# A change to a kernel

A Trainium2 kernel in Tile. Each change is traced through the code before it is run; then its result is given, and at the end why.

## The inputs

From the reference program:

~~~python
D_MODEL = 1024
BATCH = 1
SEQ = 1024
DEPTH = 1
DEC_BATCH = 8
DEC_SEQ = 8
PAST_LEN = 2048
PAGE_SIZE = 128
N_HEADS = 8
QK_NOPE = 64
QK_ROPE = 32
V_DIM = 64
Q_LORA = 256
KV_LORA = 256
MLA_WIDTH = N_HEADS * V_DIM
ATTN_SCALE = 1.0 / math.sqrt(QK_NOPE + QK_ROPE)
ROPE_BASE = 10000.0
Q_BLOCK = 128
LRU_WIDTH = 512
LRU_BLOCKS = 8
LRU_BLOCK = LRU_WIDTH // LRU_BLOCKS
CONV_W = 4
LRU_C = 8.0
EPS = 1e-6
IN_WIDTHS = (Q_LORA, KV_LORA, QK_ROPE, MLA_WIDTH, LRU_WIDTH, LRU_WIDTH, D_MODEL, D_MODEL)
IN_COLS = sum(IN_WIDTHS)
kernel_name = 'hybrid_mla_rglru_decode_step'
~~~

The reference program's inputs, by name, type and shape:

~~~text
x_prompt: float32 [1, 1024, 1024]
x_sample: float32 [8, 8, 1024]
c_prompt: float32 [1, 1024]
c_sample: float32 [8, 1024]
cache_ckv: float32 [1, 160, 128, 256]
cache_kpe: float32 [1, 160, 128, 32]
state_conv: float32 [1, 8, 3, 512]
state_lru: float32 [1, 8, 512]
page_table: int32 [8, 16]
ada_w: float32 [1, 1024, 3072]
ada_b: float32 [1, 3072]
norm_w: float32 [1, 1024]
w_in: float32 [1, 1024, 4128]
q_norm_w: float32 [1, 256]
kv_norm_w: float32 [1, 256]
w_uq: float32 [1, 256, 8, 96]
w_uk: float32 [1, 256, 8, 64]
w_uv: float32 [1, 256, 8, 64]
conv_w: float32 [1, 4, 512]
conv_b: float32 [1, 512]
lru_wa: float32 [1, 8, 64, 64]
lru_ba: float32 [1, 512]
lru_wx: float32 [1, 8, 64, 64]
lru_bx: float32 [1, 512]
lru_lambda: float32 [1, 512]
w_oa: float32 [1, 512, 1024]
w_ob: float32 [1, 512, 1024]
w_out: float32 [1, 1024, 1024]
final_norm_w: float32 [1024]
~~~

## The kernel

This version passes the check below. Parts that the changes do not touch are left out, as marked.

~~~python
import math
from contextlib import ExitStack
import concourse.bass as bass
import concourse.tile as tile
from concourse import bass_utils, mybir
from concourse._compat import with_exitstack
from concourse.masks import make_identity
F32 = mybir.dt.float32
F32R = mybir.dt.float32r
BF16 = mybir.dt.bfloat16
I32 = mybir.dt.int32
AF = mybir.ActivationFunctionType
OP = mybir.AluOpType
AX = mybir.AxisListType
PSUM = bass.MemoryType.PSUM
P = 128
D = 1024
NP = 1024
NB, NT = 8, 8
NS = NB * NT
N = NP + NS
KC = D // P
H = 8
PAGES = 16
EPS = 1e-6
SCALE = 1.0 / math.sqrt(96.0)
NEG = -1e30
GRP = [(0, 364), (364, 362), (726, 362)]
NU = 3 + NP + NB * 11
NC = NU - 3
CGRP = [(0, 372), (372, 370), (742, 370)]
V_BSH, V_BSC, V_NW, V_QW, V_CW, V_CB, V_BA, V_BX, V_LAM, V_H0, V_ST = 0, 8, 16, 24, 26, 42, 46, 50, 54, 58, 90
V_ALL = V_ST + 4 * 24
C_SEL, C_SELP, C_SELS, C_SELF, C_SUB, C_ALL = 0, 16, 144, 272, 400, 401
@with_exitstack
def trunk_step(ctx: ExitStack, tc: tile.TileContext, a, o):
    nc = tc.nc
    V, S, G, T = nc.vector, nc.scalar, nc.gpsimd, nc.tensor
    def f(ap):
        return ap.bitcast(F32)
    def split(hi, lo, src):
        S.copy(hi, src)
        V.tensor_tensor(lo, src, f(hi), OP.subtract)
    def mm3(out, lhs, rhs, start, stop):
        T.matmul(out, lhs[0], rhs[0], start=start, stop=False)
        T.matmul(out, lhs[0], rhs[1], start=False, stop=False)
        T.matmul(out, lhs[1], rhs[0], start=False, stop=stop)
    def pool(stack, name, bufs=1, **kw):
        return stack.enter_context(tc.tile_pool(name=name, bufs=bufs, reuse_waits="tile", **kw))
    const = pool(ctx, "const")
    state = pool(ctx, "state", 4)
    dram = ctx.enter_context(tc.tile_pool(name="dram", bufs=1, space=bass.MemoryType.DRAM))
    g_dram = dram.tile([20, P, N], F32, name="g_dram")
    vec = const.tile([P, V_ALL], F32, name="vec")
    cst = const.tile([P, C_ALL], F32, name="cst")
    sgs = const.tile([P, D], F32, name="sgs")
# ... lines 57 to 60 left out
    ident = const.tile([P, P], F32, name="ident")
    make_identity(nc, ident)
    ident_b = const.tile([P, P], BF16, name="ident_b")
    V.tensor_copy(ident_b, ident)
    ident_r = const.tile([P, P], F32R, name="ident_r")
    V.tensor_copy(ident_r, ident)
    ones = const.tile([P, P], F32, name="ones")
    V.memset(ones, 1.0)
    mneg = const.tile([P, P], BF16, name="mneg")
    V.memset(mneg, 0.0)
    G.affine_select(mneg, mneg, pattern=[[-1, P]], compare_op=OP.is_ge, fill=NEG, base=0, channel_multiplier=1)
    nhalf = const.tile([P, 1], F32, name="nhalf")
    V.memset(nhalf, -0.5)
    epst = const.tile([P, 1], F32, name="epst")
    V.memset(epst, EPS)
    rk = const.tile([P, 9, 64], F32, name="rk")
    kvw = const.tile([P, 256], F32, name="kvw")
    kpn = const.tile([P, 8, 64], F32, name="kpn")
    ats = const.tile([P, 4, NS], F32, name="ats")
    def rms_pow(out, ss, width, tmp):
        n = out.shape[0]
        G.tensor_scalar(tmp, ss, 1.0 / width, EPS, OP.mult, OP.add)
        G.tensor_tensor(out, tmp, nhalf[:n], OP.pow)
    L = [state.tile([P, NU], F32, name=f"L{c}", tag="L") for c in range(4)]
    with ExitStack() as px_:
        hp = pool(px_, "hp", side="right")
        wp = pool(px_, "wp", 2, side="right")
        hh = [hp.tile([P, N], F32R, name=f"hh{k}") for k in range(KC)]
        hl = [hp.tile([P, N], F32R, name=f"hl{k}") for k in range(KC)]
        def weights(src):
            whi = wp.tile([P, KC, P], F32R, name="whi")
            wlo = wp.tile([P, KC, P], F32R, name="wlo")
            for j in range(2):
                raw = wp.tile([P, KC // 2, P], F32, name="wraw", bufs=3)
                nc.sync.dma_start(raw, src[:, 4 * j:4 * j + 4])
                split(whi[:, 4 * j:4 * j + 4], wlo[:, 4 * j:4 * j + 4], raw)
            return whi, wlo
        def u_evac(c, ps, g):
            s, n = GRP[g]
            m = min(n, NP - s)
            S.copy(L[c][:, 3 + s:3 + s + m], ps[:, :m])
            if m < n:
                S.copy(L[c][:, 3 + NP:].rearrange("p (b t) -> p b t", b=NB)[:, :, 3:],
                       ps[:, m:n].rearrange("p (b t) -> p b t", b=NB))
        with ExitStack() as pb:
# ... lines 106 to 108 left out
            sc = p1.tile([P, KC, 32], F32, name="sc", bufs=1)
            S.activation(sc, cT, AF.Sigmoid)
            V.tensor_tensor(sc, sc, cT, OP.mult)
            bsc1 = p1.tile([P, 8], F32, name="bsc1", bufs=1)
            V.tensor_scalar(bsc1, vec[:, V_BSC:V_BSC + 8], 1.0, None, OP.add)
            aff = p1.tile([P, KC, 2, 16], F32, name="aff", bufs=1)
            def ada(src):
                aw = p1.tile([P, KC, 256], F32, name="aw")
                nc.sync.dma_start(aw, src)
                ps = px.tile([P, 256], F32, name="pada", tag="px")
                for j in range(KC):
                    t = j % 4
                    T.matmul(ps[32 * t:32 * t + 32, :], sc[:, j, :], aw[:, j, :], start=j < 4, stop=j >= 4)
                return ps
            xs = []
            for i in range(9):
                n = P if i < 8 else NS
                x = p1.tile([P, D], F32, name=f"x{i}", bufs=1)
                nc.scalar.dma_start(x[:n], a["xp"][i * P:(i + 1) * P] if i < 8 else a["xs"])
                sq = p1.tile([P, D], F32, name="sq", bufs=1)
                st = p1.tile([P, 4], F32, name="st", bufs=4)
# ... lines 130 to 134 left out
            pu = [[pj.tile([P, 512], F32, name=f"pu{c}{g}", tag="pj") for g in range(3)] for c in range(2)]
            for k in range(KC):
# ... lines 137 to 139 left out
                sa = p1.tile([P, 256], F32, name="sa")
                S.copy(sa, pa_)
                pt_ = px.tile([P, 2, 16], F32, name="padt", tag="px")
# ... lines 143 to 147 left out
                h = p1.tile([P, N], F32, name="h", bufs=1)
                for j in range(3):
                    n = 512 if j < 2 else NS
                    pt_ = px.tile([P, 512], F32, name="pxt", tag="px")
                    for i in range(4 if j < 2 else 1):
                        m = P if j < 2 else NS
                        T.transpose(pt_[:, i * P:i * P + m], xs[4 * j + i][:m, k * P:(k + 1) * P], ident[:m, :m])
                    hs = h[:, j * 512:j * 512 + n]
                    if j == 0:
                        V.tensor_scalar(hs, pt_, aff[:, k, 1, 0:1], aff[:, k, 0, 0:1], OP.mult, OP.add)
                    elif j == 1:
                        S.activation(hs, pt_, AF.Identity, bias=aff[:, k, 0, 0:1], scale=aff[:, k, 1, 0:1])
                    else:
                        h3 = hs.rearrange("p (b t) -> p b t", b=NB)
                        V.tensor_tensor(h3, pt_[:, :n].rearrange("p (b t) -> p b t", b=NB),
# ... lines 163 to 179 left out
        def bank(name, dtype=F32, shape=(P, 512)):
            return pc.tile(list(shape), dtype, name=name, tag="pc")
        def project(ct, groups=GRP):
            w = weights(a["w_in"][ct])
            for g, (s, n) in enumerate(groups):
                ps = pj.tile([P, 512], F32, name="pj", tag="pj")
                for k in range(KC):
                    mm3(ps[:, :n], [x[:, k, :] for x in w], [hh[k][:, s:s + n], hl[k][:, s:s + n]],
                        k == 0, k == KC - 1)
                yield g, s, n, ps
        with ExitStack() as pd:
            cc = pool(pd, "cc")
            smask = cc.tile([P, NB, 64], BF16, name="smask")
            nc.gpsimd.dma_start(smask, a["smask"])
            isel = cc.tile([P, P], BF16, name="isel")
# ... lines 195 to 198 left out
            pt = cc.tile([P, NB], I32, name="pt")
            nc.sync.dma_start(pt, a["pt"])
            idx = cc.tile([P, 5, NB], I32, name="idx")
# ... lines 202 to 204 left out
            cnew = cc.tile([NS, 512], F32R, name="cnew")
            knew = cc.tile([NS, 64], F32R, name="knew")
            ctn = cc.tile([P, 2, 2, NS], F32R, name="ctn")
            ktn = cc.tile([P, NS], F32R, name="ktn")
            V.memset(f(ktn[64:128]), 0.0)
            qa = cc.tile([P, 2, H, NS], F32, name="qa")
            qr = cc.tile([P, H, NS], F32, name="qr")
            ol = cc.tile([P, 2, H, NS], F32, name="ol")
            def kv_finish(i, m, ps, tmp_pool):
                tk = slice(i * P, i * P + m)
                sq = tmp_pool.tile([P, 256], F32, name="kvsq")
                st = tmp_pool.tile([P, 4], F32, name="kst", bufs=2)
                S.activation(sq[:m], ps[:m, :256], AF.Square, accum_out=st[:m, 0:1])
                rms_pow(st[:m, 2:3], st[:m, 0:1], 256, st[:m, 1:2])
                ck = tmp_pool.tile([P, 256], F32, name="ck", bufs=3)
                kn = kpn[:, i, :] if i < 8 else tmp_pool.tile([P, 64], F32, name="kn")
                V.scalar_tensor_tensor(ck[:m], ps[:m, :256], st[:m, 2:3], kvw[:m], OP.mult, OP.mult)
                kp = tmp_pool.tile([P, 64], F32, name="kp", bufs=2)
# ... lines 223 to 231 left out
            with ExitStack() as pq:
# ... lines 233 to 235 left out
                for k in range(KC):
                    raw = kq.tile([P, 576], F32, name="kqr", bufs=2)
                    nc.sync.dma_start(raw, a["w_kvq"][k])
                    w = [kq.tile([P, 576], F32R, name=f"kq{x}{k}") for x in "hl"]
# ... lines 240 to 256 left out
                sq = kq.tile([P, 256], F32, name="kvsq")
                st = kq.tile([P, 4], F32, name="kst", bufs=2)
# ... lines 259 to 262 left out
                qln = [kq.tile([P, 2, NS], F32R, name=f"qln{x}") for x in "hl"]
# ... lines 264 to 268 left out
                qta = kq.tile([NS, H, P], F32, name="qta")
                qtb = kq.tile([NS, H, P], F32, name="qtb")
                cos, sin = [rk[:NS, 8, 32 * j:32 * j + 32].rearrange("p r -> p () r").to_broadcast((NS, 4, 32))
                            for j in range(2)]
                for q in range(2):
                    hs = slice(4 * q, 4 * q + 4)
                    wq = [kq.tile([P, 4, 2, P], F32R, name=f"wq{x}") for x in "hl"]
                    for h in range(4):
                        raw = kq.tile([P, 2, P], F32, name="kqr", bufs=2)
# ... lines 278 to 282 left out
                    t1 = kq.tile([NS, 2, 4, 32], F32, name="qt1")
# ... lines 284 to 290 left out
                qn = [kq.tile([P, H, NS], F32R, name=f"qn{x}") for x in "hl"]
# ... lines 292 to 299 left out
                for j in range(2):
                    wk = [kq.tile([P, H, P], F32R, name=f"wk{x}", tag=f"wq{x}") for x in "hl"]
                    for q in range(2):
                        raw = kq.tile([P, 4, P], F32, name="kqr", bufs=2)
# ... lines 304 to 309 left out
            with ExitStack() as pq:
                p2 = pool(pq, "p2")
                lam = vec[:, V_LAM:V_LAM + 4]
                sp = p2.tile([P, 8], F32, name="sp")
                sw = p2.tile([P, 6, 4], F32, name="sw")
# ... lines 315 to 329 left out
                for c in range(4):
                    U = L[c]
# ... lines 332 to 335 left out
                    cv = p2.tile([P, 9, 3], F32, name="cv", bufs=2)
# ... lines 337 to 340 left out
                    uc = p2.tile([P, NU], F32, name="uc", bufs=2)
# ... lines 342 to 345 left out
                    for q in range(2):
                        raw = p2.tile([P, P], F32, name="gwr", bufs=2)
                        nc.sync.dma_start(raw, a["gate_w"][q, c])
                        w = [p2.tile([P, P], F32R, name=f"gw{x}", bufs=4) for x in "hl"]
                        split(w[0], w[1], raw)
                        gw.append(w)
                    r = p2.tile([P, NU], F32, name="r", bufs=2)
                    gi = p2.tile([P, NU], F32, name="gi", bufs=2)
                    for s, n in CGRP:
                        uh = p2.tile([P, 372], F32R, name="uh", bufs=2)
                        ul = p2.tile([P, 372], F32R, name="ul", bufs=2)
# ... lines 357 to 372 left out
                    lo_ = p2.tile([P, 9], F32, name="lo", bufs=2)
# ... lines 374 to 376 left out
                    for g, s, n, ps in project(4 + c):
                        sg = p2.tile([P, 364], F32, name="sg", bufs=4)
# ... lines 379 to 386 left out
            with ExitStack() as pq:
                p4 = pool(pq, "p4")
                qp = [p4.tile([P, 2, 2, H, NT], F32R, name=f"qp{i}") for i in range(2)]
# ... lines 390 to 394 left out
                KEY = (0, 2, 1, 3)
                flat = lambda x: x.rearrange("p i h t -> p (i h t)")
                for b in range(NB):
                    bt = lambda x: x.rearrange("p h (b t) -> p b h t", b=NB)[:, b]
                    qab = p4.tile([P, 2, 2, H, NT], F32R, name="qab", bufs=2)
# ... lines 400 to 405 left out
                    kr = p4.tile([P, 16, 32], F32, name="kr", bufs=2)
                    nc.gpsimd.indirect_dma_start(kr.rearrange("p k r -> p (k r)"), None, kpe_rows,
                                                 bass.IndirectOffsetOnAxis(ap=idx[:, 4, b:b + 1], axis=0))
                    st = p4.tile([64, 32], F32, name="sst", bufs=2)
                    os_ = []
                    for j in range(5):
                        if j < 4:
                            n, nt = 512, 4
                            raw = p4.tile([P, 4, 256], F32, name="raw", bufs=2)
                            nc.gpsimd.indirect_dma_start(raw.rearrange("p k r -> p (k r)"), None, ckv_rows,
                                                         bass.IndirectOffsetOnAxis(ap=idx[:, j, b:b + 1], axis=0))
                            nat = p4.tile([P, 2, 4, 256], F32R, name="nat", bufs=2)
                            G.tensor_scalar(nat[:, 0], raw, 1.0, 0.0, OP.mult, OP.add)
                            V.tensor_tensor(nat[:, 1], raw, f(nat[:, 0]), OP.subtract)
                            kn = p4.tile([P, 4, 2, 32], F32R, name="skn", bufs=2)
                            split(kn[:, :, 0, :], kn[:, :, 1, :], kr[:, 4 * j:4 * j + 4])
                            tt = [[None, None], [None, None]]
                            for i in range(2):
                                for r in range(2):
# ... lines 425 to 427 left out
                                    t_ = p4.tile([P, 512], F32R, name="tt", bufs=6)
                                    (S.copy if i == 0 else V.tensor_copy)(t_, f(pt_).rearrange("p a b -> p (a b)"))
                                    tt[r][i] = t_
                            pt_ = bank("ptk", F32R, (P, 2, P))
# ... lines 432 to 434 left out
                            kt_ = p4.tile([P, 256], F32R, name="skt", bufs=2)
                            S.copy(kt_, f(pt_).rearrange("p a b -> p (a b)"))
                            rot = [(0, 0, 256), (1, 256, 512)]
                        else:
                            n, nt = 64, 1
                            tt = [[ctn[:, i, r, :] for i in range(2)] for r in range(2)]
# ... lines 441 to 450 left out
                        tmp = p4.tile([64, 512], F32, name="stmp")
                        S.copy(tmp[:, :n], ps[64:128, :n])
                        pr = p4.tile([64, 512], F32, name="spr", bufs=2)
# ... lines 454 to 456 left out
                        S.activation(pr[:, :n], pr[:, :n], AF.Exp, bias=st[:, 16 + j:17 + j], scale=SCALE,
                                     accum_out=st[:, 8 + j:9 + j])
                        m = P if j < 4 else NS
                        pt_ = bank("ptp", F32, (P, 4, 64))
                        for k in range(nt):
                            T.transpose(pt_[:m, k, :], pr[:, k * P:k * P + m], ident[:64, :64])
                        pT = p4.tile([P, 4, P], F32R, name="spt", bufs=2)
                        split(pT[:m, :nt, :64], pT[:m, :nt, 64:], pt_[:m, :nt])
                        po = bank("spo")
                        for k in range(nt):
                            for i in range(2):
                                mv = nat[:, i, KEY[k], :] if j < 4 else cnew[:, 256 * i:256 * i + 256]
                                T.matmul(po[:, :256], pT[:m, k, :], mv, start=k + i == 0, stop=k + i == nt)
                        t1 = p4.tile([64, 256], F32, name="so1")
                        S.copy(t1, po[64:128, :256])
                        oj = p4.tile([64, 256], F32, name="soj", bufs=6)
# ... lines 473 to 481 left out
                    acc = p4.tile([64, 256], F32, name="sacc")
                    V.tensor_scalar(acc, os_[0], st[:, 24:25], None, OP.mult)
                    for j in range(1, 5):
                        V.scalar_tensor_tensor(acc, os_[j], st[:, 24 + j:25 + j], acc, OP.mult, OP.add)
                    pt_ = bank("pto", F32, (P, 2, 64))
                    for j in range(2):
                        T.transpose(pt_[:, j, :], acc[:, j * P:j * P + P], ident[:64, :64])
                    for j in range(2):
                        V.tensor_copy(bt(ol[:, j]), pt_[:, j, :].rearrange("p (h t) -> p h t", h=H))
                for c in range(20):
                    for g, s, n, ps in project(10 + c):
                        ev = p4.tile([P, 364], F32, name="ev", bufs=3)
                        (S.copy if g == 1 else V.tensor_copy)(ev[:, :n], ps[:, :n])
                        nc.sync.dma_start(g_dram[c, :, s:s + n], ev[:, :n])
            with ExitStack() as pq:
                p5 = pool(pq, "p5")
                ols = [p5.tile([P, 2, H, NS], F32R, name=f"ols{x}") for x in "hl"]
                split(ols[0], ols[1], ol)
                for q in range(2):
                    raw = p5.tile([P, 2, 256], F32, name="swvr")
                    nc.sync.dma_start(raw, a["w_uv"][q])
                    wv = [p5.tile([P, 2, 256], F32R, name=f"swv{x}") for x in "hl"]
                    split(wv[0], wv[1], raw)
                    for e in range(2):
                        pr = 2 * q + e
                        ps = bank("puv", F32, (P, 2, NS))
                        for j in range(2):
                            mm3(ps.rearrange("p a b -> p (a b)"), [x[:, j, P * e:P * e + P] for x in wv],
                                [x[:, j, 2 * pr:2 * pr + 2, :].rearrange("p a b -> p (a b)") for x in ols],
                                j == 0, j == 1)
                        S.copy(ats[0:64, pr], ps[0:64, 0, :])
                        S.copy(ats[64:128, pr], ps[64:128, 1, :])
        slab_ctx = ExitStack()
        slab = pool(slab_ctx, "slab")
        ct = [[slab.tile([P, NP], F32R, name=f"ct{x}{j}") for x in "hl"] for j in range(2)]
        ql = [[slab.tile([P, NP], F32R, name=f"ql{x}{j}") for x in "hl"] for j in range(2)]
        csr = slab.tile([P, NP], F32, name="csr")
        with ExitStack() as pq:
            p6 = pool(pq, "p6")
            wkv = []
            for k in range(KC):
                raw = p6.tile([P, 320], F32, name="kvr", bufs=3)
                nc.sync.dma_start(raw, a["w_kvq"][k, :, 256:])
                w = [p6.tile([P, 320], F32R, name=f"kv{x}{k}") for x in "hl"]
                split(w[0], w[1], raw)
                wkv.append(w)
            for i in range(8):
                tk = slice(i * P, i * P + P)
                ps = bank("pkv")
                for k in range(KC):
                    mm3(ps[:, :320], (hh[k][:, tk], hl[k][:, tk]), wkv[k], k == 0, k == KC - 1)
                ck, kn, pt_ = kv_finish(i, P, ps, p6)
                for j in range(2):
                    split(ct[j][0][:, tk], ct[j][1][:, tk], pt_[:, j, :])
            HALF = [(0, 512), (512, 512)]
            sqs = {}
            for j in range(2):
                for g, s, n, ps in project(8 + j, HALF):
                    qw = vec[:, V_QW + j:V_QW + j + 1]
                    S.activation(ql[j][0][:, s:s + n], ps[:, :n], AF.Copy, scale=qw)
                    V.scalar_tensor_tensor(ql[j][1][:, s:s + n], ps[:, :n], qw, f(ql[j][0][:, s:s + n]),
                                           OP.mult, OP.subtract)
                    sq = p6.tile([P, 512], F32, name="qsq", bufs=4)
                    S.activation(sq, ps, AF.Square)
                    sqs[j, g] = sq
            for g, (s, n) in enumerate(HALF):
                ps = bank("qss")
                for j in range(2):
                    T.matmul(ps, ones, sqs[j, g], start=j == 0, stop=j == 1)
                rq = p6.tile([P, 512], F32, name="rq")
                S.activation(rq, ps, AF.Sqrt, bias=epst, scale=1.0 / 256)
                V.reciprocal(rq, rq)
                rt = p6.tile([P, 512], F32, name="rt")
                nc.sync.dma_start(rt, a["ropeq"][:, s:s + n])
                V.tensor_tensor(csr[:, s:s + n], rt, rq, OP.mult)
    attn_pool = pool(ctx, "attn", 4, side="right")
    at = [attn_pool.tile([P, N], F32, name=f"at{j}", tag="at") for j in range(4)]
    for j in range(4):
        G.tensor_copy(at[j][:, NP:], ats[:, j])
    with ExitStack() as pc:
        p3 = pool(pc, "p3")
        ps_s = pc.enter_context(tc.tile_pool(name="ps_s", bufs=2, space=PSUM))
        ps_t = pc.enter_context(tc.tile_pool(name="ps_t", bufs=2, space=PSUM))
        ps_j = pc.enter_context(tc.tile_pool(name="ps_j", bufs=2, space=PSUM))
        keys = [p3.tile([P, 2, NP], F32R, name=f"keys{i}") for i in range(3)]
        kT = [ps_s.tile([P, 2, 512], F32, name="kT", tag="sc")]
        for i in range(8):
            T.transpose(kT[0][:64, i // 4, (i % 4) * P:(i % 4 + 1) * P], kpn[:, i, :], ident)
        for i in range(3):
            split(keys[i][64:128, 0, :], keys[i][64:128, 1, :], kT[0][:64].rearrange("p a b -> p (a b)"))
        diag = [p3.tile([P, 2, 256], F32R, name=f"diag{i}") for i in range(2)]
        for d_ in diag:
            V.memset(f(d_[:, :, 0:P]), 0.0)
        def load_split(src, shape, name, bufs):
            n = math.prod(shape)
            raw = p3.tile([P, 512], F32, name=name + "r", tag="wr", bufs=1)
            nc.sync.dma_start(raw[:, :n], src)
            hi = p3.tile([P] + shape, F32R, name=name + "h", bufs=bufs)
            lo = p3.tile([P] + shape, F32R, name=name + "l", bufs=bufs)
            split(hi.rearrange("p a b -> p (a b)"), lo.rearrange("p a b -> p (a b)"), raw[:, :n])
            return hi, lo
        vals, wv = {}, {}
        def make_value(q, i):
            if q not in wv:
                wv[q] = load_split(a["w_uv"][q], [2, 256], "wv", 1)
            w = wv[q]
            tk = slice(i * P, (i + 1) * P)
            ps = ps_j.tile([P, 512], F32, name="pv", tag="pj")
            for j in range(2):
                mm3(ps[:, :256], (ct[j][0][:, tk], ct[j][1][:, tk]), [x[:, j, :] for x in w], j == 0, j == 1)
            v = p3.tile([P, 2, 2, P], F32R, name="v", bufs=10)
            pr = ps[:, :256].rearrange("p (a b d) -> p a b d", a=2, b=2)
            for e in range(2):
                split(v[:, :, e, 64 * e:64 * e + 64], v[:, :, e, 64 - 64 * e:128 - 64 * e], pr[:, :, e, :])
            vals[q, i] = v
        def make_keys(pr):
            w = load_split(a["w_uk"][pr], [2, P], "wk", 1)
            for g in range(2):
                tk = slice(g * 512, g * 512 + 512)
                ps = ps_j.tile([P, 512], F32, name="pk", tag="pj")
                for j in range(2):
                    mm3(ps, [x[:, j, :] for x in w], (ct[j][0][:, tk], ct[j][1][:, tk]), j == 0, j == 1)
                for e in range(2):
                    kt = keys[(2 * pr + e) % 3]
                    split(kt[0:64, 0, tk], kt[0:64, 1, tk], ps[64 * e:64 * e + 64, :])
                yield
        qs = {}
        def make_query(h):
            w = load_split(a["w_uq"][h], [2, P], "wq", 2)
            q = p3.tile([P, 2, NP], F32R, name="q", bufs=2)
            qs[h] = q
            for g, (s, n) in enumerate(HALF):
                ps = ps_j.tile([P, 512], F32, name="pq", tag="pj")
                for j in range(2):
                    mm3(ps[:, :n], [x[:, j, :] for x in w], [x[:, s:s + n] for x in ql[j]], j == 0, j == 1)
                t = p3.tile([P, 512], F32, name="qt", bufs=2)
                V.tensor_tensor(t, ps, csr[:, s:s + n], OP.mult)
                S.copy(q[:, 0, s:s + n], t)
                G.tensor_tensor(q[:, 1, s:s + n], t, f(q[:, 0, s:s + n]), OP.subtract)
                yield
        probs = {}
        def scores(h, qb):
            w = (qb + 1) * P
            nch = 1 if w <= 512 else 2
            cw = max(w // nch, 256)
            used = min(cw, w)
            qt = slice(qb * P, qb * P + P)
            q, kt = qs[h], keys[h % 3]
            ps = ps_s.tile([P, 2, 512], F32, name="sc", tag="sc")
            for c in range(nch):
                ks = slice(c * cw, c * cw + cw)
                last = c == nch - 1
                mm3(ps[:, c, :cw], (q[:, 0, qt], q[:, 1, qt]), (kt[:, 0, ks], kt[:, 1, ks]), True, not last)
                if last:
                    T.matmul(ps[:, c, used - P:used], ident_b, mneg, start=False, stop=True)
            mx = p3.tile([P, 4], F32, name="mx", bufs=6)
            V.tensor_reduce(mx[:, 0:1], ps[:, :nch, :used], AX.XY, OP.max)
            V.tensor_scalar(mx[:, 1:2], mx[:, 0:1], -SCALE, None, OP.mult)
            pr = p3.tile([P, NP], F32, name="pr", bufs=4)
            S.activation(pr[:, :w].rearrange("p (a b) -> p a b", a=nch), ps[:, :nch, :used], AF.Exp,
                         bias=mx[:, 1:2], scale=SCALE, accum_out=mx[:, 2:3])
            V.reciprocal(mx[:, 3:4], mx[:, 2:3])
            G.tensor_scalar(pr[:, :w], pr[:, :w], mx[:, 3:4], 0.0, OP.mult, OP.add)
            probs[h, qb] = pr
        turned = {}
        def turn(h, g, j):
            pT = [p3.tile([P, 2, 256], F32R, name=f"pt{x}", bufs=6) for x in "hl"]
            pr = [probs[h, 2 * g + i] for i in range(2)]
            ps = ps_t.tile([P, 2, 2, P], F32, name="ptr", tag="tr")
            for k in range(2):
                for i in range(2):
                    if not (j == g and k == 1 and i == 0):
                        kc = 2 * j + k
                        T.transpose(ps[:, k, i, :], pr[i][:, kc * P:(kc + 1) * P], ident)
            if j < g:
                split(pT[0], pT[1], ps.rearrange("p k i q -> p k (i q)"))
            else:
                dg = diag[(4 * h + g) % 2]
                split(pT[0][:, 0], pT[1][:, 0], ps[:, 0].rearrange("p i q -> p (i q)"))
                split(dg[:, 0, P:], dg[:, 1, P:], ps[:, 1, 1, :])
            turned[h, g, j] = pT
        def weigh(h, g):
            e = h % 2
            po = ps_j.tile([P, 512], F32, name="po", tag="pj")
            dg = diag[(4 * h + g) % 2]
            for k in range(2 * g + 2):
                st = vals[h // 4, k][:, (h % 4) // 2, e, :]
                mv = (dg[:, 0, :], dg[:, 1, :]) if k == 2 * g + 1 else [x[:, k % 2, :] for x in turned[h, g, k // 2]]
                T.matmul(po[:, :256], st, mv[0], start=k == 0, stop=False)
                T.matmul(po[:, :256], st, mv[1], start=False, stop=k == 2 * g + 1)
                if k % 2 and k < 2 * g + 1:
                    yield
            hr, lr = (slice(0, 64), slice(64, 128)) if e == 0 else (slice(64, 128), slice(0, 64))
            tmp = p3.tile([P, 256], F32, name="at_", bufs=2)
            S.copy(tmp[hr], po[lr, :256])
            V.tensor_tensor(at[h // 2][hr, g * 256:g * 256 + 256], po[hr, :256], tmp[hr], OP.add)
            yield
        def values(q, ks):
            for k in ks:
                make_value(q, k)
                yield
        def side(h, g):
            r = []
            if h + 1 < H and g == 0:
                side.q = make_query(h + 1)
                if h % 2:
                    side.k = make_keys((h + 1) // 2)
            if h + 1 < H and g < 2:
                r.append(side.q)
                if h % 2:
                    r.append(side.k)
            if h == 0 and g < 3:
                r += [values(0, [2 * g + 2]), values(0, [2 * g + 3])]
            if h == 3 and g == 3:
                r += [values(1, [0]), values(1, [1])]
            if h == 4 and g < 3:
                r += [values(1, [2 * g + 2]), values(1, [2 * g + 3])]
            return r
        with tc.manual_schedule(engines={mybir.EngineType.PE}):
            for _ in make_keys(0):
                pass
            for _ in make_query(0):
                pass
            for _ in values(0, range(2)):
                pass
            units = [(h, g) for h in range(H) for g in range(4)]
            scores(0, 0)
            scores(0, 1)
            for n, (h, g) in enumerate(units):
                fill = []
                sd = side(h, g)
                prev = weigh(*units[n - 1]) if n else iter(())
                nxt = units[n + 1] if n + 1 < len(units) else None
                if nxt:
                    scores(nxt[0], 2 * nxt[1])
                turn(h, g, 0)
                if nxt:
                    scores(nxt[0], 2 * nxt[1] + 1)
                npv = units[n - 1][1] + 1 if n else 0
                items = [prev] * npv + sd
                slots = g + 1
                done = 0
                for j in range(1, g + 2):
                    upto = len(items) * j // slots
                    for it in items[done:upto]:
                        next(it, None)
                    done = upto
                    if j <= g:
                        turn(h, g, j)
            for _ in weigh(*units[-1]):
                pass
    slab_ctx.close()
    pm = pool(ctx, "pm", side="right")
    merged = [[pm.tile([P, N], F32R, name=f"mg{x}{c}") for x in "hl"] for c in range(KC)]
    with ExitStack() as pe:
        py = pool(pe, "py")
        ps_y = pool(pe, "ps_y", 8, space=PSUM)
        lru = [[py.tile([P, N], F32R, name=f"lru{x}{j}") for x in "hl"] for j in range(4)]
        att = [[py.tile([P, N], F32R, name=f"att{x}{j}") for x in "hl"] for j in range(4)]
        for j in range(4):
            split(lru[j][0], lru[j][1], L[j][:, :N])
        def branch(src, c, xs, g_at):
            raw = py.tile([P, 4, P], F32, name="yraw", bufs=2)
            nc.sync.dma_start(raw, src[c])
            w = state.tile([P, 2, 4, P], F32R, name="yw", tag="L")
            split(w[:, 0], w[:, 1], raw)
            sg = attn_pool.tile([P, N], F32, name="sg", tag="at")
            nc.sync.dma_start(sg, g_dram[g_at + c])
            S.activation(sg, sg, AF.Sigmoid)
            for g, (s, n) in enumerate(GRP):
                ps = ps_y.tile([P, 512], F32, name="py", tag="py")
                for k in range(4):
                    mm3(ps[:, :n], (w[:, 0, k, :], w[:, 1, k, :]), [x[:, s:s + n] for x in xs[k]], k == 0, k == 3)
                yield s, n, ps, sg
        def gate_a():
            for j in range(4):
                for s, n in GRP:
                    ga = py.tile([P, 364], F32, name="ga", bufs=2)
                    nc.sync.dma_start(ga[:, :n], g_dram[j, :, s:s + n])
                    gs = py.tile([P, 364], F32, name="gs", bufs=2)
                    S.activation(gs[:, :n], ga[:, :n], AF.Sigmoid)
                    V.tensor_tensor(ga[:, :n], ga[:, :n], gs[:, :n], OP.mult)
                    V.tensor_tensor(at[j][:, s:s + n], at[j][:, s:s + n], ga[:, :n], OP.mult)
                split(att[j][0], att[j][1], at[j])
        gate_a()
        for c in range(KC):
            t = {}
            for s, n, ps, sg in branch(a["w_ob"], c, lru, 12):
                t[s] = py.tile([P, 364], F32, name="yt", bufs=4)
                V.tensor_tensor(t[s][:, :n], ps[:, :n], sg[:, s:s + n], OP.mult)
            for s, n, ps, sg in branch(a["w_oa"], c, att, 4):
                V.tensor_tensor(sg[:, s:s + n], ps[:, :n], sg[:, s:s + n], OP.mult)
                V.tensor_tensor(t[s][:, :n], t[s][:, :n], sg[:, s:s + n], OP.add)
                split(merged[c][0][:, s:s + n], merged[c][1][:, s:s + n], t[s][:, :n])
    with ExitStack() as pe:
        po_ = pool(pe, "po")
        ps_o = pool(pe, "ps_out", 6, space=PSUM)
        ps_g = pool(pe, "ps_g", 2, space=PSUM)
        wo = []
        for k in range(KC):
            w = [po_.tile([P, D], F32R, name=f"wo{x}{k}") for x in "hl"]
            for j in range(2):
                raw = po_.tile([P, 512], F32, name="oraw", bufs=2)
                nc.sync.dma_start(raw, a["w_out"][k * P:(k + 1) * P, 512 * j:512 * j + 512])
                split(w[0][:, 512 * j:512 * j + 512], w[1][:, 512 * j:512 * j + 512], raw)
            wo.append(w)
        rows = []
        for i, c0 in enumerate((C_SELP, C_SELS, C_SELF)):
            t = po_.tile([P, D], F32, name=f"row{i}")
            for j in range(2):
                ps = ps_g.tile([P, 512], F32, name="pgb", tag="pg")
                T.matmul(ps, cst[:, c0:c0 + P], sgs[:, 512 * j:512 * j + 512], start=True, stop=True)
                V.tensor_copy(t[:, 512 * j:512 * j + 512], ps)
            rows.append(t)
        for i in range(9):
            m = P if i < 8 else NS
            tk = slice(i * P, i * P + m)
            x = po_.tile([P, D], F32, name="xo", bufs=2)
            nc.scalar.dma_start(x[:m], a["xp"][tk] if i < 8 else a["xs"])
            for j in range(2):
                js = slice(512 * j, 512 * j + 512)
                ps = ps_o.tile([P, 512], F32, name="pout", tag="po")
                for k in range(KC):
                    mm3(ps[:m], [y[:, tk] for y in merged[k]], [y[:, js] for y in wo[k]], k == 0, k == KC - 1)
                t = state.tile([P, 512], F32, name="ot", tag="L")
                V.tensor_tensor(t[:m], ps[:m], rows[0 if i < 8 else 1][:m, js], OP.mult)
                V.tensor_tensor(x[:m, js], x[:m, js], t[:m], OP.add)
            t = state.tile([P, D], F32, name="osq", tag="L")
            st = const.tile([P, 4], F32, name="ost", bufs=2)
            S.activation(t[:m], x[:m], AF.Square, accum_out=st[:m, 0:1])
            rms_pow(st[:m, 2:3], st[:m, 0:1], D, st[:m, 1:2])
            V.scalar_tensor_tensor(x[:m], x[:m], st[:m, 2:3], rows[2][:m], OP.mult, OP.mult)
            nc.sync.dma_start(o["y"][tk], x[:m])
_OUTS = {"y": (N, D), "ckv": (N, 256), "kpe": (N, 32), "conv": (P, 4, 9, 3), "lru": (P, 4, 9)}
def _layout(i):
    import numpy as np
    c = np.ascontiguousarray
    i = {k: np.asarray(v) for k, v in i.items()}
    r = {"xp": c(i["x_prompt"][0]), "xs": c(i["x_sample"].reshape(NS, D)),
         "cache_ckv": c(i["cache_ckv"][0]), "cache_kpe": c(i["cache_kpe"][0])}
    cT = np.zeros((P, KC, 32), np.float32)
    cT[:, :, 0:1] = i["c_prompt"].reshape(1, KC, P).transpose(2, 1, 0)
    cT[:, :, 1:9] = i["c_sample"].reshape(NB, KC, P).transpose(2, 1, 0)
    r["cT"] = cT
    r["pt"] = c(np.repeat(i["page_table"].T, 8, axis=0))
    per = lambda v: v.reshape(-1, P).T
    vec = np.zeros((P, V_ALL), np.float32)
    ada_b = i["ada_b"][0]
    vec[:, V_BSH:V_BSH + 8], vec[:, V_BSC:V_BSC + 8] = per(ada_b[:D]), per(ada_b[D:2 * D])
    vec[:, V_NW:V_NW + 8], vec[:, V_QW:V_QW + 2] = per(i["norm_w"][0]), per(i["q_norm_w"][0])
    vec[:, V_CW:V_CW + 16] = i["conv_w"][0].reshape(4, 4, P).transpose(2, 1, 0).reshape(P, 16)
    for at, name in ((V_CB, "conv_b"), (V_BA, "lru_ba"), (V_BX, "lru_bx"), (V_LAM, "lru_lambda")):
        vec[:, at:at + 4] = per(i[name][0])
    vec[:, V_H0:V_H0 + 32] = i["state_lru"][0].reshape(NB, 4, P).transpose(2, 1, 0).reshape(P, 32)
    vec[:, V_ST:] = i["state_conv"][0].reshape(NB, 3, 4, P).transpose(3, 2, 0, 1).reshape(P, 96)
    r["vec"] = vec
    ada = i["ada_w"][0].reshape(KC, P, 3, KC, P)
    r["ada_ss"] = c(ada[:, :, :2].transpose(3, 1, 0, 2, 4).reshape(KC, P, KC, 256))
    r["ada_g"] = c(ada[:, :, 2].reshape(KC, P, 4, 256).transpose(2, 1, 0, 3))
    r["rows"] = c(np.stack([ada_b[2 * D:], i["final_norm_w"]]))
    r["kvw"] = c(i["kv_norm_w"])
    w_in = i["w_in"][0]
    order = np.r_[1056:1568, 1568:2080, 0:256, 544:1056, 2080:3104, 3104:4128]
    r["w_in"] = c(w_in[:, order].reshape(KC, P, 30, P).transpose(2, 1, 0, 3))
    swap = np.r_[16:32, 0:16]
    r["w_kvq"] = c(np.concatenate([w_in[:, :544], w_in[:, 512 + swap]], 1).reshape(KC, P, 576))
    uq = i["w_uq"][0]
    uq = np.concatenate([uq, uq[:, :, 64 + swap]], 2).reshape(2, P, H, P)
    r["w_uq"] = c(uq.transpose(2, 1, 0, 3))
    r["w_uk"] = c(i["w_uk"][0].reshape(2, P, 4, P).transpose(2, 1, 0, 3))
    r["w_uv"] = c(i["w_uv"][0].reshape(2, P, 2, 256).transpose(2, 1, 0, 3))
    ukT = np.zeros((2, P, H, P), np.float32)
    ukT[:, :64] = i["w_uk"][0].reshape(2, P, H, 64).transpose(0, 3, 2, 1)
    r["w_ukT"] = ukT
    gate = np.zeros((2, 4, P, P), np.float32)
    for q, name in enumerate(("lru_wa", "lru_wx")):
        for n in range(8):
            e = 64 * (n % 2)
            gate[q, n // 2, e:e + 64, e:e + 64] = i[name][0, n]
    r["gate_w"] = gate
    r["w_oa"] = c(i["w_oa"][0].reshape(4, P, KC, P).transpose(2, 1, 0, 3))
    r["w_ob"] = c(i["w_ob"][0].reshape(4, P, KC, P).transpose(2, 1, 0, 3))
    r["w_out"] = c(i["w_out"][0])
    half = 16
    inv = np.power(10000.0, -np.arange(half) / half).astype(np.float32)
    pos = np.r_[np.arange(NP), 2048 + np.tile(np.arange(NT), NB)].astype(np.float32)
    ang = pos[:, None] * inv[None, :]
    cos, sin = np.cos(ang), np.sin(ang)
    cos, sin = np.concatenate([cos, cos], 1), np.concatenate([-sin, sin], 1)
    rk = np.zeros((9 * P, 64), np.float32)
    rk[:N, :32], rk[:N, 32:] = cos, sin
    r["ropek"] = c(rk.reshape(9, P, 64).transpose(1, 0, 2))
    r["ropeq"] = c(np.concatenate([np.ones((64, NP), np.float32), cos[:NP].T, sin[:NP].T], 0))
    cst = np.zeros((P, C_ALL), np.float32)
    for t in range(4):
        for j in range(9):
            cst[32 * t + j, C_SEL + j] = 1.0
            if j:
                cst[32 * t + j, C_SELS + NT * (j - 1):C_SELS + NT * j] = 1.0
        cst[32 * t, C_SELP:C_SELP + P] = 1.0
    cst[9, C_SELP:C_SELP + P] = cst[9, C_SELS:C_SELS + P] = cst[10, C_SELF:C_SELF + P] = 1.0
    cst[:, C_SUB] = np.arange(P) % 8
    r["cst"] = cst
    mask = np.full((P, NB, NB, NT), 0.0, np.float32)
    mask[:64] = NEG
    for row in range(64):
        for b in range(NB):
            mask[row, b, b, :row % 8 + 1] = 0.0
    r["smask"] = mask.reshape(P, NB, NS)
    return r
def kernel(**inputs):
    import numpy as np
    import concourse.bacc as bacc
    arrays = _layout(inputs)
    nc = bacc.Bacc("TRN2", target_bir_lowering=False, num_devices=1)
    a = {k: nc.dram_tensor(k, v.shape, mybir.dt.from_np(v.dtype), kind="ExternalInput").ap() for k, v in arrays.items()}
    o = {k: nc.dram_tensor("out_" + k, v, F32, kind="ExternalOutput").ap() for k, v in _OUTS.items()}
    with tile.TileContext(nc) as tc:
        trunk_step(tc, a, o)
    r = bass_utils.run_bass_kernel_spmd(nc, [arrays], core_ids=[0]).results[0]
    y, ckv, kpe = (r["out_" + k] for k in ("y", "ckv", "kpe"))
    conv = r["out_conv"].transpose(2, 3, 1, 0).reshape(9, 3, 512)
    lru = r["out_lru"].transpose(2, 1, 0).reshape(9, 512)
    c = np.ascontiguousarray
    return (c(y[:NP].reshape(1, NP, D)), c(y[NP:].reshape(NB, NT, D)),
            c(ckv[:NP].reshape(1, 1, NP, 256)), c(kpe[:NP].reshape(1, 1, NP, 32)),
            c(conv[:1][None]), c(lru[:1][None]),
            c(ckv[NP:].reshape(1, NB, NT, 256)), c(kpe[NP:].reshape(1, NB, NT, 32)),
            c(conv[1:][None]), c(lru[1:][None]))
~~~

## The check

Each version is built for the chip and then run in the instruction-level simulator with its race detector on. The run must end, and the outputs must be finite and agree with the reference within bounds. A version can fail by a data race, a semaphore race, a deadlock, NaN or inf, wrong values, a read of memory that it has not written, or a refusal by the build. The simulator fills memory that was never written with NaN and refuses most reads of bytes that still belong to an earlier tile. Tile gives a tile its slot at its first write; tiles of one tag take their slots in the order in which the code first writes them, while other ready work may be reordered; a deadlock over slots is found when the kernel is built.

## Change 1, to the kernel above

~~~diff
--- before.py
+++ after.py
@@ -682,7 +682,7 @@
                 yield
         def side(h, g):
             r = []
-            if h + 1 < H and g == 0:
+            if h + 1 < H and g == 1:
                 side.q = make_query(h + 1)
                 if h % 2:
                     side.k = make_keys((h + 1) // 2)
@@ -690,26 +690,27 @@
                 r.append(side.q)
                 if h % 2:
                     r.append(side.k)
-            if h == 0 and g < 3:
-                r += [values(0, [2 * g + 2]), values(0, [2 * g + 3])]
-            if h == 3 and g == 3:
-                r += [values(1, [0]), values(1, [1])]
-            if h == 4 and g < 3:
-                r += [values(1, [2 * g + 2]), values(1, [2 * g + 3])]
+            if h == 0 and g == 3:
+                r += [values(0, [k]) for k in range(7, -1, -1)]
+            if h == 3 and g < 2:
+                r += [values(1, [k]) for k in ((7, 6, 5, 4) if g else (3, 2))]
+            if h == 4 and g == 3:
+                r += [values(1, [k]) for k in (1, 0)]
             return r
         with tc.manual_schedule(engines={mybir.EngineType.PE}):
             for _ in make_keys(0):
                 pass
             for _ in make_query(0):
                 pass
-            for _ in values(0, range(2)):
-                pass
-            units = [(h, g) for h in range(H) for g in range(4)]
-            scores(0, 0)
-            scores(0, 1)
+            units = [(h, g) for h in range(H) for g in range(3, -1, -1)]
+            scores(0, 6)
+            scores(0, 7)
             for n, (h, g) in enumerate(units):
-                fill = []
                 sd = side(h, g)
+                if n == 0:
+                    for it in sd[:6]:
+                        next(it)
+                    sd = sd[6:]
                 prev = weigh(*units[n - 1]) if n else iter(())
                 nxt = units[n + 1] if n + 1 < len(units) else None
                 if nxt:
~~~

### Trace

1. The diff, hunk by hunk.
 - `g == 0` becomes `g == 1` for creating `side.q` and `side.k`. This touches tags `q`, `wq`, `wk`, the three `keys` tiles and PSUM tag `pj`. The following `if h + 1 < H and g < 2` is unchanged.
 - The `values` calls move: (0,3) gets k = 7..0, (3,1) gets 7,6,5,4, (3,0) gets 3,2, and (4,3) gets 1,0. This touches tag `v` (10 buffers) and `vals`.
 - The initial `values(0, range(2))` is removed.
 - `units` now runs g = 3,2,1,0 in each head, and the first scores are blocks 6 and 7. This touches `pr` (4), `pt` (6 each), `diag`, and tags `sc` and `tr`.
 - `fill` is dropped. At n = 0 six items of `sd` run first, and the rest are kept.

2. Are the values of heads 0-3 made in time? `side(0, 3)` gives eight generators, k = 7,6,5,4,3,2,1,0. `for it in sd[:6]: next(it)` makes 7..2. `sd[6:]` leaves k = 1 and k = 0. At n = 0, npv = 0 and slots = 4, so upto = 0, 1, 1, 2 and both run. `weigh(0,3)` first advances in unit (0,2) and reads `vals[0, 0..7]`, all of which exist. This closes.

3. Does the second set fit ten `v` slots? The first eight tiles occupy slots 1-8 in the order k = 7..0. In unit (3,1), k = 7,6 take slots 9,10, and k = 5,4 take the slots of old 7,6. The last reader of those is `weigh(3,3)`, whose four advances are all issued in unit (3,2). In unit (3,0), k = 3,2 take old 5,4, last read by `weigh(3,2)` in unit (3,1). In unit (4,3), k = 1,0 take old 3,2, last read by `weigh(3,1)` in unit (3,0). `weigh(3,0)` needs only k = 0,1, which are untouched. `weigh(4,3)` runs in unit (4,2), after all eight new ones. No cycle arises.

4. Can the six `pt` buffers of each half deadlock? Unit (0,3) turns four pairs. In unit (0,2), items = 4 × `prev`, slots = 3. `turn(0,2,0)` takes the fifth. Then upto = 1 and `weigh(0,3)` consumes pair 0. `turn(0,2,1)` takes the sixth. Then upto = 2 consumes pair 1. `turn(0,2,2)` reuses pair 0's slot, whose readers are already issued. The last trip has upto = 4 and finishes `weigh`. Later, (0,1) starts with three live pairs and turns two, (0,0) has two plus one, and (1,3) has one plus four. All stay within six.

5. `pr` has four buffers. A unit holds two, and the next unit's scores take two more. The next reuse comes one unit later, after all turns of the old unit in code order. `diag[(4 * h + g) % 2]` gives 1,0,1,0 for g = 3,2,1,0 and then 1 for the next head, so neighbours still alternate. `weigh(0,3)` ends in unit (0,2), before `turn(0,1,1)` rewrites `diag[1]`. This closes.

6. Is the query of the next head complete when its first scores are issued? `make_query` allocates one `q` of [P, 2, 1024] and then loops over `HALF = [(0, 512), (512, 512)]`, with `yield` after each half. One `next` writes columns 0..511, and the second writes 512..1023.
 - Head 0: `for _ in make_query(0)` drains both halves, so `scores(0, 6)` and `scores(0, 7)` read columns 768..1023 that are written.
 - Unit (0,1): `side` creates `side.q = make_query(1)` and appends it once. Items = [prev]*3 + [side.q], so there is one `next` for q. It sets `qs[1]` and writes `q[:, 0, 0:512]` and `q[:, 1, 0:512]`. The second half remains.
 - Unit (0,0): `side(0, 0)` appends `side.q` again, but that only builds a list. `nxt` = (1,3), so `scores(nxt[0], 2 * nxt[1])` is `scores(1, 6)`. Then comes `turn(0, 0, 0)`, then `scores(1, 7)`, and only then the j loop whose `next(it, None)` writes columns 512..1023.

7. What does `scores(1, 6)` read? `qt = slice(768, 896)`, and the matmul weights are `q[:, 0, 768:896]` and `q[:, 1, 768:896]`. The only writers under that tile are `S.copy(q[:, 0, s:s + n], t)` and the `G.tensor_tensor` into `q[:, 1, ...]`, with s = 512. Both are traced after the read. Could Tile move them ahead? Dependencies come from access order in the code, so the later write becomes a write after the read and waits for it. PE is also under `manual_schedule`, so its order is that of the code. The half's own projection matmul stands after both score groups on that queue. The read meets bytes that this tile has never written.

8. Could the slot hold valid data by chance? `qs[1]` is the second tile of tag `q` with `bufs=2`, so its slot has no earlier query. Its bytes are unwritten, or belonged to a closed pool's tile such as those of `p6`. From head 2 on, the slot belonged to the query of head h-2. The simulator refuses either case.

9. In the original order the next head began with blocks 0 and 1 in unit (h,3), after `g < 2` had advanced the generator twice in units (h,0) and (h,1). The reversed order puts the second advance in the very unit that issues blocks 6 and 7.

10. The keys have the same gap. `make_keys(1)` starts in unit (1,1) and writes columns 0..511 of rows 0..63 of `keys[2]`. `scores(2, 6)` in unit (1,0) uses cw = 448 and reads 448..895 in its second chunk, while 512..895 of head 2's lower rows come later. `keys[2]` has only rows 64..127 filled by then. Step 6 comes earlier, since `keys[1]` for head 1 was completed by `make_keys(0)`.

11. Weighing. The value, `pt`, `pr` and `diag` rotations close, so no slot deadlock is seen at build. The query gap is certain on every schedule, first met at `scores(1, 6)` in unit (0,0), and the key gap follows in head 1. NaN in the scores would be the alternative name, but the memory concerned is unwritten or another tile's, so the forecast is a refused read of it.

Verdict before the run: it reads memory that it has not written, or goes out of bounds (chance of passing: 2 in 100).

### Result

The version read memory that it had not written, or went out of bounds.

~~~text
RuntimeError: Attempt to read data for sbuf tensor q_7881 (id: 1069) accessed memory that's potentially conflicting with
  - ev_6798 (line 493, id: 911)
~~~

## Trying a fix

Step 6 found this fault: q_7881 is the query tile of head 1, read by scores(1, 6) before its second half is written, and ev_6798 is an earlier tile on those bytes, step 8's second case. Both generators, side.q and step 10's side.k, need two advances before unit (h,0).

~~~diff
--- before.py
+++ after.py
@@ -683,9 +683,9 @@
         def side(h, g):
             r = []
-            if h + 1 < H and g == 1:
+            if h + 1 < H and g == 2:
                 side.q = make_query(h + 1)
                 if h % 2:
                     side.k = make_keys((h + 1) // 2)
-            if h + 1 < H and g < 2:
+            if h + 1 < H and g in (1, 2):
                 r.append(side.q)
                 if h % 2:
~~~

Units (h,2) and (h,1) each advance both generators, so all 1024 columns of query and keys are traced before unit (h,0) issues scores(h+1, 6). The older query in that slot was last read in unit (h-1,1), and the keys rewritten belong to heads other than h. In unit (h,2) six items over three slots still finish weigh before the projections, with at most six pt pairs live. A hidden slot deadlock is the remaining risk, and looks small. Chance of passing: 90 in 100.

The patched version passed the check.

The run confirms the cure: both halves of query and keys now come before the next head's first scores. The patched version was not run on a chip. It gives up the start at `g == 1`, still with one half per unit; neither changed line was tested alone. "both generators" and "six items over three slots" hold for odd h below 7; even h has only `side.q` and so five items in unit (h,2), still finishing `weigh` first.

## Why change 1 failed

The rule comes from the stated check (most reads of bytes that still belong to an earlier tile are refused, a matmul's read of its weights here among them) and from the code's order: a write traced after a read cannot serve it, and the manual PE schedule keeps the second projection behind both score groups.

The original kernel was protected by its order: the advances fell in (h,0) and (h,1), and the next head's scores began in (h,3).

By the code's order a chip would multiply leftover bytes as queries and give wrong scores (not run).

The trace in hindsight. The forecast was right, and by the true cause. Step 6 decided it, with step 7 fixing the columns. Step 10 is false where it says "`keys[2]` has only rows 64..127 filled by then": the first trip of `make_keys(1)` in unit (1,1) has also filled rows 0..63 for columns 0..511. Only 512..895 of those rows are missing for `scores(2, 6)`, so its gap stands (not run by itself). The result settles step 8's open choice: the bytes belonged to an earlier tile, one of the closed pool `p4`. The patched version supports the closings of the value, `pt`, `pr` and `diag` rotations in steps 2 to 5.

To carry over. When the order of work units changes under a generator that fills a tile in parts, count the `next` calls made before the first reader of each part, since the first reader may now need the last part.
